# A change to a kernel

A Trainium2 kernel in Tile. Each change is traced through the code before it is run; then its result is given, and at the end why.

## The inputs

From the reference program:

~~~python
D_MODEL = 1024
BATCH = 1
SEQ = 1024
DEPTH = 1
ATTN_WIDTH = D_MODEL // 2
SSM_WIDTH = D_MODEL - ATTN_WIDTH
HEAD_DIM = 64
N_Q_HEADS = ATTN_WIDTH // HEAD_DIM
N_KV_HEADS = 2
Q_PER_KV = N_Q_HEADS // N_KV_HEADS
KV_WIDTH = N_KV_HEADS * HEAD_DIM
WINDOW = 128
BLOCK = 128
SSM_GROUP = 16
N_SSM_GROUPS = SSM_WIDTH // SSM_GROUP
STATE = 64
D_FF = 4 * D_MODEL
IN_WIDTH = ATTN_WIDTH + 2 * KV_WIDTH + SSM_WIDTH
N_MOD = 6
EPS = 1e-6
NEG_INF = -1e30
DT_MIN = 1e-3
DT_MAX = 1e-1
kernel_name = "hymba_swa_s5_sqrelu_adaln"
_drawn_inputs = setup_inputs
def setup_inputs(seed: int = 0) -> dict:
    key = jax.random.key(seed)
    ks = jax.random.split(key, 32)
    f32 = jnp.float32
    def nrm(k, shape, scale):
        return jax.random.normal(k, shape, f32) * scale
    def gain(k, shape):
        return 1.0 + 0.05 * jax.random.normal(k, shape, f32)
    L, G, P, C = DEPTH, N_SSM_GROUPS, STATE, SSM_GROUP
    n_idx = jnp.arange(P, dtype=f32)[None, None, :]
    return {
        "x": nrm(ks[0], (BATCH, SEQ, D_MODEL), 1.0),
        "c": nrm(ks[1], (BATCH, D_MODEL), 1.0),
        "w_ada": nrm(ks[2], (L, D_MODEL, N_MOD * D_MODEL), 0.5 * D_MODEL ** -0.5),
        "b_ada": nrm(ks[3], (L, N_MOD * D_MODEL), 0.02),
        "pre_mix_g": gain(ks[4], (L, D_MODEL)),
        "w_in": nrm(ks[5], (L, D_MODEL, IN_WIDTH), D_MODEL ** -0.5),
        "attn_sinks": nrm(ks[6], (L, N_Q_HEADS), 0.5),
        "lam_re": -0.5 * jnp.exp(0.05 * jax.random.normal(ks[7], (L, G, P), f32)),
        "lam_im": math.pi * n_idx + 0.01 * jax.random.normal(ks[8], (L, G, P), f32),
        "log_dt": jax.random.uniform(ks[9], (L, G), f32, math.log(DT_MIN), math.log(DT_MAX)),
        "b_re": nrm(ks[10], (L, G, P, C), (2.0 * C) ** -0.5),
        "b_im": nrm(ks[11], (L, G, P, C), (2.0 * C) ** -0.5),
        "c_re": nrm(ks[12], (L, G, C, P), (2.0 * P) ** -0.5 * 4.0),
        "c_im": nrm(ks[13], (L, G, C, P), (2.0 * P) ** -0.5 * 4.0),
        "d_skip": nrm(ks[14], (L, SSM_WIDTH), 1.0),
        "w_glu": nrm(ks[15], (L, SSM_WIDTH, SSM_WIDTH), SSM_WIDTH ** -0.5),
        "b_glu": nrm(ks[16], (L, SSM_WIDTH), 0.02),
        "attn_out_g": gain(ks[17], (L, ATTN_WIDTH)),
        "ssm_out_g": gain(ks[18], (L, SSM_WIDTH)),
        "w_out": nrm(ks[19], (L, D_MODEL, D_MODEL), D_MODEL ** -0.5),
        "post_mix_g": gain(ks[20], (L, D_MODEL)),
        "pre_mlp_g": gain(ks[21], (L, D_MODEL)),
        "w_mlp_in": nrm(ks[22], (L, D_MODEL, D_FF), D_MODEL ** -0.5),
        "w_mlp_out": nrm(ks[23], (L, D_FF, D_MODEL), D_FF ** -0.5),
        "post_mlp_g": gain(ks[24], (L, D_MODEL)),
    }
def setup_inputs(seed=0):
    import zlib
    import numpy as np
    out = dict(_drawn_inputs(seed))
    spreads = {}
    factors = {'pre_mix_g': 3.466,
     'attn_sinks': 3.321,
     'lam_re': 8.0,
     'b_glu': 8.0,
     'attn_out_g': 5.806,
     'ssm_out_g': 5.423,
     'post_mix_g': 3.548,
     'pre_mlp_g': 3.499,
     'post_mlp_g': 4.282}
    for name, (base, spread) in spreads.items():
        noise = np.random.default_rng([zlib.crc32(name.encode()), seed]).standard_normal(out[name].shape)
        drawn = base * np.exp(spread * noise) if base else spread * noise
        out[name] = __import__('jax').numpy.asarray(drawn.astype(out[name].dtype))
    for name, factor in factors.items():
        out[name] = (out[name] * factor).astype(out[name].dtype)
    return out
~~~

## The kernel

This version passes the check below. Parts that the changes do not touch are left out, as marked.

~~~python
import math
from contextlib import ExitStack
import concourse.bass as bass
import concourse.tile as tile
from concourse import mybir
from concourse._compat import with_exitstack
from concourse.masks import make_identity
F32 = mybir.dt.float32
F32R = mybir.dt.float32r
BF16 = mybir.dt.bfloat16
AF = mybir.ActivationFunctionType
ALU = mybir.AluOpType
AX = mybir.AxisListType
P = 128
D = 1024
S = 1024
NT = 8
KC = 8
FF = 4096
NF = FF // P
G = 32
CI = 16
NST = 64
W = 512
EPS = 1e-6
BIG = 1e31
SLOPES = [2.0 ** (-(h + 1)) for h in range(8)]
@with_exitstack
def tile_hymba(ctx: ExitStack, tc: tile.TileContext, x, c, w_ada, b_ada, pre_mix_g, w_in,
# ... lines 30 to 33 left out
    V, A, PL, T, SY = nc.vector, nc.scalar, nc.gpsimd, nc.tensor, nc.sync
# ... lines 35 to 38 left out
    cp = ctx.enter_context(tc.tile_pool(name="const", bufs=1))
    sp = ctx.enter_context(tc.tile_pool(name="slots", bufs=1))
    pp = ctx.enter_context(tc.tile_pool(name="psum", bufs=1, space=bass.MemoryType.PSUM))
    dp = ctx.enter_context(tc.tile_pool(name="dram", bufs=1, space=bass.MemoryType.DRAM))
    cnt = [0]
    def nm(s):
        cnt[0] += 1
        return f"{s}_{cnt[0]}"
    def ct(shape, dt, name):
        return cp.tile(shape, dt, tag=name, name=nm(name))
    def slot(tag, shape, dt, name):
        return sp.tile(shape, dt, tag=tag, name=nm(name))
    NBANK = {"A": 4, "B": 2, "C": 1, "D": 1}
    def ps(tag, name="ps"):
        return pp.tile([P, 512], F32, tag=tag, name=nm(name), bufs=NBANK[tag])
    rot = [0]
    def psR(tags, name="pr"):
        rot[0] += 1
        return ps(tags[rot[0] % len(tags)], name)
    def bc(ap, axis, n):
        a = ap.unsqueeze(axis)
        sh = list(a.shape)
        sh[axis] = n
        return a.broadcast_to(sh)
    def f32(ap):
        return ap.bitcast(F32)
    def mm3(ps, lh, ll, rh, rl, first, last):
        T.matmul(ps, lh, rh, start=first, stop=False)
        T.matmul(ps, lh, rl, start=False, stop=False)
        T.matmul(ps, ll, rh, start=False, stop=last)
    def tt(e, o, a, b, op):
        e.tensor_tensor(o, a, b, op=op)
    MUL, ADD, SUB = ALU.mult, ALU.add, ALU.subtract
# ... lines 72 to 74 left out
    ident = ct([P, P], F32, "ident")
# ... lines 76 to 84 left out
    def small_loads():
        vrow = S5[:, 3840:3968]
        A.dma_start(vrow[0:8], pre_mlp_g.rearrange("o (r f) -> (o r) f", f=P))
        A.dma_start(vrow[8:12], b_glu.rearrange("o (r f) -> (o r) f", f=P))
        for kv in range(2):
            A.dma_start(vrow[12:16, kv * 64:kv * 64 + 64],
                        attn_out_g[0].rearrange("(k i d) -> k i d", k=2, i=4)[kv])
        A.dma_start(vrow[16:20], ssm_out_g.rearrange("o (r f) -> (o r) f", f=P))
        A.dma_start(dsk, d_skip[0].rearrange("(g c) -> g c", c=CI))
        A.dma_start(snk, attn_sinks[0].partition_broadcast(P))
# ... lines 95 to 97 left out
    ad = {}
    def pin(ins):
        tc.keep_in_program_order(ins)
    def load_x(j):
        pin(SY.dma_start(xn[j // 4][:, j % 4, :], x[j]))
    def load_k(k):
        ad[k] = []
        for q in range(2):
            a = slot((("S0", "S1"), ("S2", "S3"), ("S6", "G2S"))[k % 3][q], [P, 4, 2, P], F32, "ad")
            for s in range(2):
                pin(SY.dma_start(a[:, :, s, :], w_ada_k[:, 4 * q:4 * q + 4, s, k, :]))
            ad[k].append(a)
    def load_wu(k):
        pin(SY.dma_start(wur[:, k % 2], w_in[k * P:(k + 1) * P, 768:1280]))
# ... lines 112 to 118 left out
    ones = ct([P, P], F32, "ones")
# ... lines 120 to 131 left out
    vps = ps("D")
# ... lines 133 to 135 left out
    A.activation(cact, cT, AF.Tanh, scale=0.5)
    V.tensor_scalar(cact, cact, 0.5, 0.5, op0=MUL, op1=ADD)
# ... lines 138 to 146 left out
    def ada_parts(srcs):
        n = 1
        for d in srcs[0].shape[1:]:
            n *= d
        ap_ = ps("D", "ada")
        for q in range(KC):
            c0 = 32 * (q % 4)
            T.matmul(ap_[c0:c0 + 32, 0:n], cact32[:, q], srcs[q], start=q < 4, stop=q >= 4)
        n_ada[0] += 1
        o = parts_ada[:, n_ada[0] % 2, 0:n]
        A.activation(o, ap_[:, 0:n], AF.Copy)
        return o, ap_[:, 2 * P:2 * P + n]
# ... lines 159 to 164 left out
    def rsqrt(o, i):
        PL.tensor_scalar(o, i, EPS, None, op0=ADD)
        tt(PL, o, o, nhalf[:, 0:1], ALU.pow)
# ... lines 168 to 170 left out
    def params0():
# ... lines 172 to 179 left out
        MAGIC = 12582912.0
# ... lines 181 to 240 left out
    def norm_x(j):
        t = xn[j // 4][:, j % 4, :]
        A.activation(junk, t, AF.Square, scale=1.0 / 32.0, accum_out=ms[:, j:j + 1])
        rsqrt(rr[:, j:j + 1], ms[:, j:j + 1])
        if j != 2:
            V.tensor_scalar(t, t, rr[:, j:j + 1], None, op0=MUL)
        else:
            A.activation(t, t, AF.Copy, scale=rr[:, j:j + 1])
    def w_split(k):
        wr = wur[:, k % 2]
        A.activation(wuh[:, k, :], wr, AF.Copy)
        tt(PL, wul[:, k, :], wr, f32(wuh[:, k, :]), SUB)
# ... lines 253 to 261 left out
    def c_loads():
        for h in range(2):
            src = (c_re, c_im)[h][0]
            pin(SY.dma_start(craw[:, :, 64 * h:64 * h + 64], src.rearrange("(q g) c n -> (g c) q n", q=4)))
# ... lines 266 to 282 left out
    def b_loads():
        for h in range(2):
            src = (b_re, b_im)[h][0]
            pin(SY.dma_start(braw[64 * h:64 * h + 64, 0], src.rearrange("g p c -> p g c")))
# ... lines 287 to 299 left out
    def vecs2():
        small_loads()
        vps = ps("C", "vps")
        T.transpose(vps[:, 0:20], S5[0:20, 3840:3968], ident[0:20, 0:20])
        V.tensor_copy(vt[:, 64:84], vps[:, 0:20])
    Ft = slot("B6", [P, G, P], F32, "F")
    def f_group(qg):
        gs = slice(4 * qg, 4 * qg + 4)
        eq = S5[:, 3072:3584].rearrange("p (g s c) -> p g s c", g=4, s=8)
# ... lines 309 to 316 left out
        for g in range(4):
            T.transpose(fps[:, g * P:(g + 1) * P], eq[:, g].rearrange("p s c -> p (s c)"), ident)
        A.activation(Ft[:, gs].rearrange("p g n -> p (g n)"), fps, AF.Copy)
    G1 = ct([P, KC], F32, "G1")
    sh1 = ct([P, KC], F32, "sh1")
# ... lines 322 to 325 left out
    def u_step(j, k):
        if k == 0:
            ups[j] = ps("A", "u")
        h, o = j // 4, (j % 4) * P
        mm3(ups[j], hh[h][:, k, o:o + P], hl[h][:, k, o:o + P], wuh[:, k, :], wul[:, k, :],
            k == 0, k == KC - 1)
    def h_step(k, h):
        tp = ps("B", "xt")
        for jj in range(4):
            T.transpose(tp[:, jj * P:(jj + 1) * P], xn[h][:, jj, k * P:(k + 1) * P], ident)
        full = hf[:, k % 2]
        A.activation(full, tp, AF.Identity, scale=G1[:, k:k + 1], bias=sh1[:, k:k + 1])
        A.activation(hh[h][:, k, :], full, AF.Copy)
        tt(V, hl[h][:, k, :], full, f32(hh[h][:, k, :]), SUB)
    load_k(1)
    load_k(2)
    for k in range(KC):
# ... lines 343 to 355 left out
        for e in range(2):
            T.matmul(aps[:, e:e + 1], part[:, e * P:(e + 1) * P], sel[:, 0:1], start=True, stop=True)
        V.tensor_scalar(sh1[:, k:k + 1], aps[:, 0:1], bT[:, k:k + 1], None, op0=ADD)
        V.scalar_tensor_tensor(G1[:, k:k + 1], aps[:, 1:2], bsc[:, 0, k:k + 1], g_mix[:, k:k + 1],
                               op0=ADD, op1=MUL)
# ... lines 361 to 377 left out
    w_ada_v = w_ada.rearrange("(k p) n -> k p n", p=P)
    def ada_acc(s, acc, raws):
        for q in range(KC):
            ab = slot(raws[q % len(raws)], [P, D], F32, "adm")
            pin(SY.dma_start(ab, w_ada_v[q, :, s * D:(s + 1) * D]))
            if q == 0:
                V.tensor_scalar(acc, ab, cact[:, 0:1], None, op0=MUL)
            else:
                V.scalar_tensor_tensor(acc, ab, cact[:, q:q + 1], acc, op0=MUL, op1=ADD)
            yield
    def mods2():
        for s in (3, 4):
            acc = slot("G1S", [P, D], F32, "macc")
            yield from ada_acc(s, acc, ("S3", "S6", "S7"))
            mp = ps("D", "mp")
            for k in range(KC):
                T.matmul(mp[:, k:k + 1], acc[:, k * P:(k + 1) * P], ones[:, 0:1], start=True, stop=True)
            if s == 3:
                tt(V, sh2, mp[:, 0:KC], bT[:, 24:32], ADD)
            else:
                tt(V, G2, mp[:, 0:KC], bsc[:, 1], ADD)
                tt(V, G2, G2, g_mlp, MUL)
            yield
    gd5 = dp.tile([P, D], F32, name="gate5")
    g1 = {}
    def gates():
        for s, gain in ((5, post_mlp_g), (2, post_mix_g)):
            acc = slot("G1S", [P, D], F32, "macc")
            yield from ada_acc(s, acc, ("S3", "S7"))
            brow = slot("S3", [1, D], F32, "brow")
            pin(SY.dma_start(brow, b_ada[:, s * D:(s + 1) * D]))
            tt(V, acc[0:1], acc[0:1], brow, ADD)
            gb = slot("S7", [P, D], F32, "gb")
            pin(SY.dma_start(gb, gain[0].partition_broadcast(P)))
            yield
            g = acc if s == 2 else gb
            for h in range(2):
                gp = ps("D", "gp")
                sl = slice(h * 512, h * 512 + 512)
                T.matmul(gp, ones, acc[:, sl], start=True, stop=True)
                tt(V, g[:, sl], gp, gb[:, sl], MUL)
            if s == 5:
                SY.dma_start(gd5, g)
            else:
                g1[0] = g
            yield
    bg = mods2()
    def bg_steps(n):
        for _ in range(n):
            next(bg, None)
    for k in range(KC):
        h_step(k, 1)
        if k % 2 == 0:
            f_group(4 + k // 2)
        bg_steps(2)
    usb = slot("B8", [P, G, 8, CI], F32, "usb")
    for j in range(8):
        if j >= 4:
            for k in range(KC):
                u_step(j, k)
            bg_steps(1)
        A.activation(usb[:, :, 7 - j, :], ups[j].rearrange("p (g c) -> p g c", g=G), AF.Copy)
    U = slot("B9", [P, G, P], F32, "U")
    for qg in range(8):
        tp = psR("AABABAC", "ut")
        for g in range(4):
            T.transpose(tp[:, g * P:(g + 1) * P], usb[:, 4 * qg + g].rearrange("p s c -> p (s c)"), ident)
        A.activation(U[:, 4 * qg:4 * qg + 4].rearrange("p g n -> p (g n)"), tp, AF.Copy)
    cs = slot("G2S", [P, 2, G, 16], F32, "cs")
    R = slot("JK", [P, 512], F32, "R")
    V.tensor_copy(cs[:, 0, :, 0], par[:, 4])
    V.tensor_copy(cs[:, 1, :, 0], par[:, 5])
    m = 1
    while m < 16:
# ... lines 452 to 462 left out
        m *= 2
    V.tensor_scalar(cs[:, 1], cs[:, 1], sgn[:, 0:1], None, op0=MUL)
    tt(V, Bt, cs[:, :, :, 15], bc(rho, 1, 2), MUL)
    Rv = R.rearrange("p (g d) -> p g d", g=G)
# ... lines 467 to 471 left out
    def cs4(v, gs):
        return cs[:, v, gs].unsqueeze(2).broadcast_to([P, 4, 8, 16])
    def gCd(t):
        return t.rearrange("p (g C d) -> p g C d", g=4, C=8)
    for qg in range(8):
        vp, vs = [psR("AABABAC", "vp") for _ in range(2)]
        for g in range(4):
            gg = 4 * qg + g
            for c0, c1, src in ((0, P, 128 * gg - 1),) if gg else ((0, 1, 0), (1, P, 0)):
                rhs = Uf[:, src:src + c1 - c0]
                cols = slice(g * P + c0, g * P + c1)
                T.matmul(vp[:, cols], Ft[:, gg, :], rhs, start=True, stop=True)
                T.matmul(vs[0:64, cols], Ft[:, gg, 64:128], rhs, start=True, stop=True)
                T.matmul(vs[64:128, cols], Ft[:, gg, 0:64], rhs, start=True, stop=True)
        gs = slice(4 * qg, 4 * qg + 4)
        o = Vs[:, :, gs].rearrange("p C g d -> p g C d")
        t = gCd(m2[:, qg % 2])
        tt(V, o, gCd(vp), cs4(0, gs), MUL)
        tt(V, t, gCd(vs), cs4(1, gs), MUL)
# ... lines 491 to 495 left out
    kT = slot("S4", [P, 8, P], F32, "kT")
    vT = slot("S6", [P, 8, P], F32, "vT")
    def scan():
        k1, k2 = m2[:, 0, 0:G], m2[:, 0, G:2 * G]
        for C in range(8):
            if C:
                y, x0 = Vs[:, C - 1, :, 15], Vs[:, C, :, 0]
                tt(V, k1, y, Bt[:, 0], MUL)
                tt(V, k2[0:64], y[64:128], Bt[64:128, 1], MUL)
                tt(V, k2[64:128], y[0:64], Bt[0:64, 1], MUL)
                tt(V, x0, x0, k1, ADD)
                tt(V, x0, x0, k2, ADD)
            blk = Vs[:, C].rearrange("p g d -> p (g d)")
            V.tensor_tensor_scan(blk, R, blk, 0.0, op0=MUL, op1=ADD)
    def tables():
        cst = S5[:, 0:1024].rearrange("p (v g c) -> p v g c", v=2, g=G)
        cps = ps("C", "cps")
        for q in range(4):
            T.transpose(cps[:, q * P:(q + 1) * P], craw[:, q, :], ident)
        V.tensor_scalar(cst[:, 0].rearrange("p g c -> p (g c)"), cps, sgn[:, 0:1], None, op0=MUL)
        A.activation(cst[0:64, 1], cst[64:128, 0], AF.Copy)
        A.activation(cst[64:128, 1], cst[0:64, 0], AF.Copy, scale=-1.0)
        Gs = slot("B6", [P, G, 8, CI], F32, "Gs")
        for qg in range(4):
            tg = S5[:, 3072:3968].rearrange("p (g s c) -> p g s c", g=8, s=7)
            gs = slice(8 * qg, 8 * qg + 8)
            shp = [P, 8, 7, CI]
            pwr = pw[:, 0, 0:7, gs].rearrange("p s g -> p g s").unsqueeze(3).broadcast_to(shp)
            pwi = pw[:, 1, 0:7, gs].rearrange("p s g -> p g s").unsqueeze(3).broadcast_to(shp)
            A.activation(Gs[:, gs, 0], cst[:, 0, gs], AF.Copy)
            tt(V, Gs[:, gs, 1:8], bc(cst[:, 0, gs], 2, 7), pwr, MUL)
            tt(V, tg, bc(cst[:, 1, gs], 2, 7), pwi, MUL)
            tt(V, Gs[:, gs, 1:8], Gs[:, gs, 1:8], tg, ADD)
        Kt = slot("B8", [CI, G, P], F32, "K")
        for b in range(2):
            kp = psR("CB", "kp")
            for r in range(4):
                for q in range(4):
                    gg = 16 * b + 4 * r + q
                    T.matmul(kp[32 * q:32 * q + CI, r * P:(r + 1) * P], bb[:, 0, gg],
                             Gs[:, gg].rearrange("p s c -> p (s c)"), start=True, stop=True)
            for q in range(4):
                A.activation(Kt[:, 16 * b + q:16 * b + 16:4], kp[32 * q:32 * q + CI].rearrange("p (r n) -> p r n", r=4),
                             AF.Copy)
        dps = psR("CB", "dps")
        T.transpose(dps[0:CI, 0:G], dsk, ident[0:G, 0:G])
        dsT = ct([CI, G], F32, "dsT")
        V.tensor_copy(dsT, dps[0:CI, 0:G])
        kd = S5[0:CI, 1536:2048].rearrange("p (g c) -> p g c", g=G)
        tt(V, kd, bc(ident[0:CI, 0:CI], 1, G), bc(dsT, 2, CI), MUL)
        tt(V, Kt[:, :, 0:CI], Kt[:, :, 0:CI], kd, ADD)
        Tt = slot("B7", [P, G, P], F32, "T")
        A.activation(Tt, bc(ident, 1, G), AF.Copy, scale=0.0)
        for s in range(8):
            j = 7 - s
# ... lines 551 to 553 left out
    for m in [4, 5, 0, 1, 2, 3]:
        wr = slot("S0", [P, KC, P], F32, "wr")
        ws = []
        for kh in range(2):
            k4 = slice(4 * kh, 4 * kh + 4)
            if m < 4:
                for kv in range(2):
                    SY.dma_start(wr[:, k4, kv * 64:kv * 64 + 64], w_in_q[:, k4, kv, m, :])
            else:
                SY.dma_start(wr[:, k4, :], w_in_k[:, k4, m - 4, :])
            w_ = slot(("S1", "S2")[kh], [P, 2, 4, P], F32R, "wqk")
            A.activation(w_[:, 0], wr[:, k4], AF.Copy)
            tt(V, w_[:, 1], wr[:, k4], f32(w_[:, 0]), SUB)
            ws.append(w_)
        dst = (qT[:, m] if m < 4 else (kT, vT)[m - 4])
        pq = [ps("A", "pq") for _ in range(2)]
        for k in range(KC):
            w_ = ws[k // 4]
            for h in range(2):
                mm3(pq[h], w_[:, 0, k % 4], w_[:, 1, k % 4], hh[h][:, k, :], hl[h][:, k, :], k == 0, k == KC - 1)
        for h in range(2):
            o = dst.rearrange("p n (j l) -> p j n l", j=8)[:, 4 * h:4 * h + 4]
            A.activation(o, pq[h].rearrange("p (j n l) -> p j n l", j=4, n=8), AF.Copy,
                         scale=0.125 if m < 4 else 1.0)
        if m == 4:
            scan()
        elif m == 5:
            Gs, Tt = tables()
        else:
            bg_steps(6)
    bg_steps(99)
    z = slot("B8", [P, 8, W], F32, "z")
    Gw = slot("S7", [P, 2, 4, P], F32, "Gw")
    m3 = slot("S3", [P, 2, 512], F32, "m3")
    for qg in range(8):
        gs = slice(4 * qg, 4 * qg + 4)
        gw = Gw[:, qg % 2]
        SY.dma_start(gw[0:64], Gs[64:128, gs].rearrange("p g s c -> p g (s c)"))
        SY.dma_start(gw[64:128], Gs[0:64, gs].rearrange("p g s c -> p g (s c)"))
        y = Vs[:, :, gs].rearrange("p C g d -> p g C d")
        t = (m2, m3)[qg % 2]
        for v in range(2):
            tt(V, gCd(t[:, v]), y, cs4(v, gs), MUL)
        yp = psR("CD", "yp")
        for g in range(4):
            gg = 4 * qg + g
            yo = yp[:, g * P:(g + 1) * P]
            T.matmul(yo, U[:, gg, :], Tt[:, gg, :], start=True, stop=False)
            T.matmul(yo, t[:, 0, g * P:(g + 1) * P], Gs[:, gg].rearrange("p s c -> p (s c)"),
                     start=False, stop=False)
            T.matmul(yo, t[:, 1, g * P:(g + 1) * P], gw[:, g], start=False, stop=True)
        A.activation(z[:, :, 64 * qg:64 * qg + 64].rearrange("p i (g o) -> p g i o", g=4),
                     yp.rearrange("p (g i o) -> p g i o", g=4, i=8), AF.Gelu_apprx_tanh)
    zh = slot("B6", [P, 4, S], F32R, "zh")
    zl = slot("B7", [P, 4, S], F32R, "zl")
    for f in range(4):
        for h in range(2):
            tp = psR("CD", "zt")
            for i in range(4):
                T.transpose(tp[:, i * P:(i + 1) * P], z[:, 4 * h + i, f * P:(f + 1) * P], ident)
            sl = slice(h * 512, h * 512 + 512)
            A.activation(zh[:, f, sl], tp, AF.Copy)
            tt(V, zl[:, f, sl], tp, f32(zh[:, f, sl]), SUB)
    hd = [[slot((("B2", "B3"), ("B9", "B4"))[v][h], [P, 2, 4, 512], F32R, "hd") for h in range(2)]
          for v in range(2)]
    AB = slot("B0", [P, 4, 1024], F32, "AB")
    ABf = AB.rearrange("p a b -> p (a b)")
    SB = ABf[:, 0:2064].rearrange("p (u i k) -> p u i k", u=4, i=4)
    Vd = ABf[:, 2064:3088].rearrange("p (n d) -> p n d", n=8)
    PB = slot("B1", [P, 4, 1024], F32, "PB")
    rf = ABf[:, 2064:2320].rearrange("p (h q) -> p h q", h=2)
    tmp = ABf[:, 2320:2576].rearrange("p (h q) -> p h q", h=2)
    dtab = ABf[:, 2576:2832].rearrange("p (h q) -> p h q", h=2)
    tb16 = ABf[:, 3088:3728].bitcast(BF16)
    before = ABf[:, 3728:3856]
    slI = tb16[:, 0:1024].rearrange("p (i q) -> p i q", i=8)
    dt16 = tb16[:, 1024:1280]
    sgb = slot("G2S", [P, 2, 512], F32, "sg")
    PL.iota(rf.rearrange("p h (j l) -> p h j l", j=8), [[-128, 2], [-1, 8], [-8, 16]], base=128,
            channel_multiplier=0, allow_small_or_imprecise_dtypes=True)
    for i in range(8):
        V.tensor_scalar(slI[:, i], ident, -SLOPES[i], None, op0=MUL)
    rc = ct([P, 1], F32, "rc")
    tt(V, tmp[:, 1], rf[:, 1], ident, MUL)
    V.tensor_reduce(rc, tmp[:, 1], axis=AX.X, op=ADD, negate=True)
    V.tensor_scalar(before, rf[:, 1], rc, 0.0, op0=ADD, op1=ALU.is_gt)
    V.tensor_scalar(dtab, rf, rc, None, op0=ADD)
    V.tensor_scalar(tmp, dtab, 0.0, None, op0=ALU.is_lt)
    V.scalar_tensor_tensor(tmp, dtab, 128.0, tmp, op0=ALU.is_ge, op1=ADD)
    V.scalar_tensor_tensor(dt16.rearrange("p (h q) -> p h q", h=2), tmp, BIG, dtab, op0=MUL, op1=ADD)
    Vt = PB[:, 3].rearrange("p (n d) -> p n d", n=8)
    for n in range(0, 8, 4):
        tp = ps("B", "vt")
        for i in range(4):
            T.transpose(tp[:, i * P:(i + 1) * P], vT[:, n + i, :], ident)
        V.tensor_copy(Vt[:, n:n + 4].rearrange("p n d -> p (n d)"), tp)
    tt(PL, Vd[:, 1:8], Vt[:, 0:7], Vt[:, 1:8], SUB)
    ssa = slot("S5", [P, S], F32, "ssa")
    sqb = slot("S7", [P, 2, 512], F32, "sq")
    ssav = ssa.rearrange("p (j n l) -> p j n l", j=8, n=8)
    def unit_heads(t, u):
        return t.rearrange("p (v t i) -> p t v i", v=2, t=2)[:, u % 2]
    def scores(u, hook=None):
        n, i2 = u // 2, u % 2
        k0 = 0 if n else 1
        Sb = SB[:, u % 4]
        st_ = ct([P, 2, 4], F32, f"sm{u % 4}")
        nmx, den = st_[:, 0], st_[:, 1]
        sps = [ps("A", "sc") for _ in range(2)]
        sc = [sps[e // 2][:, 256 * (e % 2) + 128 * k0:256 * (e % 2) + 256] for e in range(4)]
        prev = None
        for i in range(2):
            for t in range(2):
                for kv in range(2):
                    if t == 0:
                        ins = T.matmul(sc[2 * kv + i], slI[:, 4 * kv + 2 * i2 + i], dt16[:, 128 * k0:],
                                       start=True, stop=False)
                    else:
                        ins = T.matmul(sc[2 * kv + i], qT[64 * kv:64 * kv + 64, 2 * i2 + i, n, :],
                                       kT[64 * kv:64 * kv + 64, n - 1 + k0:n + 1, :].rearrange("p n k -> p (n k)"),
                                       start=False, stop=True)
                    if prev is not None:
                        tc.add_manual_dep(ins.ins, prev.ins.name,
                                          mybir.DependencyInfo(mybir.DependencyClass.NoSync, mybir.DependencyReason.DATA),
                                          reason="pairs of row groups")
                    prev = ins
        for kv in range(2):
            o = Sb[:, 2 * kv:2 * kv + 2, 0:P]
            if n:
                V.tensor_reduce(o, sps[kv].rearrange("p (i h k) -> p i k h", i=2, h=2), axis=AX.X, op=ALU.max)
            else:
                A.activation(o, sps[kv].rearrange("p (i k) -> p i k", i=2)[:, :, P:], AF.Copy)
        V.tensor_reduce(nmx, Sb, axis=AX.X, op=ALU.max, negate=True)
        if hook:
            hook()
        for i in range(4):
            A.activation(Sb[:, i], Sb[:, i], AF.Exp, bias=nmx[:, i:i + 1], accum_out=den[:, i:i + 1])
        V.reciprocal(den, den)
        tt(V, Sb[:, :, 0:P], Sb[:, :, 0:P], bc(den, 2, P), MUL)
        if u + 4 < 16:
            sink(u)
    def sink(u):
        A.activation(SB[:, u % 4, :, P].rearrange("p (v i) -> p v i", v=2), unit_heads(snk, u), AF.Copy)
    def probs_t(u):
        Sb = SB[:, u % 4]
        tp = ps("B", "pt")
        for i in range(4):
            T.transpose(tp[:, i * P:(i + 1) * P], Sb[:, i, 0:P], ident)
        A.activation(PB[:, u % 3, 0:512], tp, AF.Copy)
        if u >= 2:
            e_ = u // 2 >= 8
            src = PB[:, u % 3, 0:512] if e_ else tp
            tt(PL if e_ else V, PB[:, u % 3, 512:1024].rearrange("p (i q) -> p i q", i=4),
               src.rearrange("p (i q) -> p i q", i=4), bc(before, 1, 4), MUL)
    def values(n):
        op = ps("A", "pv")
        for u in (2 * n, 2 * n + 1):
            PT = PB[:, u % 3]
            c0 = 256 * (u % 2)
            for e, vs in enumerate((Vt, Vd)[:2 if n else 1]):
                for kv in range(2):
                    T.matmul(op[64 * kv:64 * kv + 64, c0:c0 + 256], vs[:, n, 64 * kv:64 * kv + 64],
                             PT[:, 512 * e + 256 * kv:512 * e + 256 * kv + 256],
                             start=(e == 0), stop=(e == 1 or n == 0))
        ov = op.rearrange("p (i j l) -> p i j l", i=4, j=8)
        for h in range(2):
            js = slice(4 * h, 4 * h + 4)
            oh, ol = [hd[0][h][:, e].rearrange("p k (j n l) -> p k j n l", j=4, n=8)[:, :, :, n, :] for e in range(2)]
            A.activation(oh, ov[:, :, js], AF.Copy)
            tt(V, ol, ov[:, :, js], f32(oh), SUB)
        sq = sqb[:, n % 2].rearrange("p (i q) -> p i q", i=4)
        A.activation(sq.rearrange("p i q -> p (i q)"), op, AF.Square)
        tt(PL, sq[:, 0:2], sq[:, 0:2], sq[:, 2:4], ADD)
        tt(PL, ssav[:, :, n, :], sq[:, 0].rearrange("p (j l) -> p j l", j=8),
           sq[:, 1].rearrange("p (j l) -> p j l", j=8), ADD)
    w_glu_k = w_glu.rearrange("(k p) f -> p k f", p=P)
    wgh = [slot(("S0", "S1")[i], [P, 2, W], F32R, "wgh") for i in range(2)]
    wgl = [slot(("S2", "S6")[i], [P, 2, W], F32R, "wgl") for i in range(2)]
    th = slot("JK", [P, W], F32, "th")
    ssz = ct([P, NT], F32, "ssz")
    ones_r = slot("PW", [1, P], F32R, "ones_r")
    V.tensor_copy(ones_r, ones[0:1])
    wgr = [slot(t, [P, 2, W], F32, "wgr") for t in ("G2S", "S3")]
    for i in range(2):
        SY.dma_start(wgr[i], w_glu_k[:, 2 * i:2 * i + 2, :])
        A.activation(wgh[i], wgr[i], AF.Copy)
        tt(V, wgl[i], wgr[i], f32(wgh[i]), SUB)
    SY.dma_start(th[0:1], b_glu)
    sgb = slot("G2S", [P, 2, W], F32, "sg")
    bgr = slot("S3", [1, 2, W], F32R, "bgr")
    A.activation(bgr[:, 0], th[0:1], AF.Copy)
    tt(V, bgr[:, 1], th[0:1], f32(bgr[:, 0]), SUB)
    def glu(j):
        gp = ps("D", "gl")
        sl = slice(j * P, j * P + P)
        for k in range(4):
            mm3(gp, zh[:, k, sl], zl[:, k, sl], wgh[k // 2][:, k % 2], wgl[k // 2][:, k % 2], k == 0, False)
        for e in range(2):
            T.matmul(gp, ones_r, bgr[:, e], start=False, stop=e == 1)
        A.activation(th, gp, AF.Tanh, scale=0.5)
        sg = sgb[:, j % 2]
        V.scalar_tensor_tensor(sg, th, 1.0, z[:, j], op0=ADD, op1=MUL)
        A.activation(th, sg, AF.Square, scale=0.5 / 32.0, accum_out=ssz[:, j:j + 1])
        tp = ps("C", "gt")
        for f in range(4):
            T.transpose(tp[:, f * P:(f + 1) * P], sg[:, f * P:(f + 1) * P], ident)
        o = slice((j % 4) * P, (j % 4) * P + P)
        hi, lo = [hd[1][j // 4][:, e, :, o] for e in range(2)]
        tv = tp.rearrange("p (f t) -> p f t", f=4)
        A.activation(hi, tv, AF.Copy, scale=0.5)
        V.scalar_tensor_tensor(lo, tv, 0.5, f32(hi), op0=MUL, op1=SUB)
    ra = ct([P, 16], F32, "ra")
    def rms_attn(ss):
        rp = ps("D", "rp")
        o = ra[:, 0:8]
        for j in range(NT):
            T.matmul(rp[:, j:j + 1], ss[:, j * P:(j + 1) * P], ones[:, 0:1], start=True, stop=True)
        V.tensor_scalar(o, rp[:, 0:8], 1.0 / W, EPS, op0=MUL, op1=ADD)
        tt(PL, o, o, nhalf[:, 0:8], ALU.pow)
    def rms_ssm():
        o = ra[:, 8:16]
        V.tensor_scalar(o, ssz, 1024.0 / W, EPS, op0=MUL, op1=ADD)
        tt(PL, o, o, nhalf[:, 0:8], ALU.pow)
    woh, wol, wor = {}, {}, {}
    def wout_load(v, i):
        wr = wor[v, i] = slot(("S0", "S3", "S1", "S2")[i], [P, D], F32, "wor")
        if v == 0:
            for kv in range(2):
                r0 = (kv * 4 + i) * 64
                SY.dma_start(wr[64 * kv:64 * kv + 64, :], w_out[r0:r0 + 64, :])
        else:
            SY.dma_start(wr, w_out[W + i * P:W + (i + 1) * P, :])
    def wout_hi(v, i):
        A.activation(woh[v][:, i, :], wor[v, i], AF.Copy, scale=(g_att, g_ssm)[v][:, i:i + 1])
    def wout_lo(v, i):
        return V.scalar_tensor_tensor(wol[v][:, i, :], wor[v, i], (g_att, g_ssm)[v][:, i:i + 1],
                                      f32(woh[v][:, i, :]), op0=MUL, op1=SUB)
    def wol0():
        wol[0] = slot("B5", [P, 4, D], F32R, "wol")
        for i in range(4):
            pin(wout_lo(0, i))
    def po(j, v, banks, evict):
        h, o = j // 4, (j % 4) * P
        for nh in range(2):
            sl = slice(nh * 512, nh * 512 + 512)
            p_ = psR(banks, "po")
            for i in range(4):
                T.matmul(p_, hd[v][h][:, 0, i, o:o + P], woh[v][:, i, sl], start=i == 0, stop=False)
                T.matmul(p_, hd[v][h][:, 1, i, o:o + P], woh[v][:, i, sl], start=False, stop=False)
            for i in range(4):
                T.matmul(p_, hd[v][h][:, 0, i, o:o + P], wol[v][:, i, sl], start=False, stop=i == 3)
            evict(sl, p_)
    mixd = dp.tile([NT, P, D], F32, name="mixd")
    def po_ssm(j):
        mt = slot(("S6", "G2S")[j % 2], [P, D], F32, "mixs")
        po(j, 1, "CD", lambda sl, p_: A.activation(mt[:, sl], p_, AF.Copy, scale=ra[:, 8 + j:9 + j]))
        SY.dma_start(mixd[j], mt)
    for u in range(4):
        sink(u)
    scores(0)
    scores(1)
    scores(2)
    for n in range(8):
        if n == 6:
            for i in range(4):
                wout_hi(0, i)
        for u in (2 * n, 2 * n + 1):
            if u + 3 < 16:
                scores(u + 3, wol0 if u + 3 == 15 else None)
            probs_t(u)
        values(n)
        if n < 4:
            glu(2 * n)
            glu(2 * n + 1)
        if n == 4:
            rms_ssm()
            woh[1] = slot("B8", [P, 4, D], F32R, "woh")
            wol[1] = slot("B7", [P, 4, D], F32R, "wol")
            woh[0] = slot("B6", [P, 4, D], F32R, "woh")
            for i in range(4):
                wout_load(1, i)
            for i in range(4):
                wout_hi(1, i)
                wout_lo(1, i)
                wout_load(0, i)
        if n >= 5:
            for j in ((0, 1), (2, 3, 4), (5, 6, 7))[n - 5]:
                po_ssm(j)
    hp = [slot(("B0", "B2")[h], [P, 2, 4, 512], F32R, "h2") for h in range(2)]
    hs = [slot(("B1", "B9")[h], [P, 2, 2, 2, 512], F32R, "h2s") for h in range(2)]
    xs = dp.tile([NT, P, D], F32, name="xs")
    m1s = ct([P, 4, NT], F32, "m1s")
    def h2_part(j, mx_):
        h, o = j // 4, (j % 4) * P
        full = slot("S3", [P, KC, P], F32, "h2f")
        for q in range(2):
            tp = psR("BC", "x2t")
            ks = slice(4 * q, 4 * q + 4)
            for i in range(4):
                k = 4 * q + i
                T.transpose(tp[:, i * P:(i + 1) * P], mx_[:, k * P:(k + 1) * P], ident)
            for i in range(4):
                k = 4 * q + i
                if j == NT - 1 and q == 1:
                    V.tensor_scalar(full[:, k], tp[:, i * P:(i + 1) * P], G2[:, k:k + 1], sh2[:, k:k + 1],
                                    op0=MUL, op1=ADD)
                else:
                    A.activation(full[:, k], tp[:, i * P:(i + 1) * P], AF.Identity, scale=G2[:, k:k + 1],
                                 bias=sh2[:, k:k + 1])
            if q == 0:
                src = full[:, ks].rearrange("p (a b) t -> p a b t", a=2)
                hi, lo = [hs[h][:, :, e, :, o:o + P] for e in range(2)]
            else:
                src = full[:, ks]
                hi, lo = [hp[h][:, e, :, o:o + P] for e in range(2)]
            V.tensor_copy(hi, src)
            tt(V, lo, src, f32(hi), SUB)
    junk = slot("JK", [P, D], BF16, "junk")
    g1p = g1[0]
    mx = {}
    def po_attn(j):
        mx[j] = slot(("S6", "S7", "S1")[j % 3], [P, D], F32, "mix")
        SY.dma_start(mx[j], mixd[j])
        po(j, 0, "A", lambda sl, p_: V.scalar_tensor_tensor(mx[j][:, sl], p_, ra[:, j:j + 1], mx[j][:, sl],
                                                            op0=MUL, op1=ADD))
    rms_attn(ssa)
    def rsqrt2(o, i0, i1):
        PL.tensor_scalar(o, i0, i1, EPS, op0=ADD, op1=ADD)
        tt(PL, o, o, nhalf[:, 0:1], ALU.pow)
    def residual(j):
        jc = slice(j, j + 1)
        xin = slot("S4", [P, D], F32, "xin")
        SY.dma_start(xin, x[j])
        mx_ = mx[j]
        if j < NT - 1:
# ... lines 889 to 894 left out
            rsqrt(m1s[:, 3, jc], m1s[:, 2, jc])
            V.tensor_scalar(mx_, xin, m1s[:, 3, jc], None, op0=MUL)
            return
        hv = [slice(0, 512), slice(512, 1024)]
        mg = slot("B8", [P, 4, D], F32, "mg")[:, 0]
        for e, sl in enumerate(hv):
            A.activation(junk[:, sl], mx_[:, sl], AF.Square, scale=1.0 / 32.0, accum_out=mls[:, e:e + 1])
            tt(V, mg[:, sl], mx_[:, sl], g1p[:, sl], MUL)
        rsqrt2(m1s[:, 1, jc], mls[:, 0:1], mls[:, 1:2])
        for e, sl in enumerate(hv):
            V.scalar_tensor_tensor(xin[:, sl], mg[:, sl], m1s[:, 1, jc], xin[:, sl], op0=MUL, op1=ADD)
            A.activation(junk[:, sl], xin[:, sl], AF.Square, scale=1.0 / 32.0, accum_out=mls[:, 2 + e:3 + e])
        SY.dma_start(xs[j], xin)
        rsqrt2(m1s[:, 3, jc], mls[:, 2:3], mls[:, 3:4])
        for sl in hv:
            V.tensor_scalar(mx_[:, sl], xin[:, sl], m1s[:, 3, jc], None, op0=MUL)
    mls = ct([P, 4], F32, "mls")
    for j in range(NT):
# ... lines 913 to 916 left out
    NP_ = NF // 2 - 2
    NPA = NF // 2
    acct = [slot(("B3", "B4", "B5")[h], [P, 2, 4, 512], F32, "facc") for h in range(3)]
    acc = [acct[k // 2][:, k % 2] for k in range(6)]
    w1p = w1.rearrange("(k p) (c f) -> c p k f", p=P, f=2 * P)
    w1c = w1.rearrange("(k p) (c f) -> c p k f", p=P, f=P)
    w2c = w2.rearrange("(c p) (l d) -> c p l d", p=P, l=2)
    def parts(hi, lo, src):
        A.activation(hi, src, AF.Copy)
        tt(V, lo, src, f32(hi), SUB)
    ht = [slot(("B8", "B7")[i], [P, 2, 2, 2, 512], F32R, "h2t") for i in range(2)]
    hb = [hs[0][:, 0], hs[0][:, 1], hs[1][:, 1], ht[0][:, 0], ht[0][:, 1], ht[1][:, 0], ht[1][:, 1]]
    def h_operands():
# ... lines 930 to 941 left out
    RB = 6
# ... lines 943 to 945 left out
    KIND = ("A11", "Qa", "Qa'", "A12", "S3", "S2", "S1", "S4", "Qb", "Qb'", "A22")
    NB = len(KIND)
    ring = dict(made=0, free=-4, done=set())
    def block(m):
        return w1t[(m % RB) // 2][:, m % 2]
    def where(p, kind):
        return NB * (p - 1) + KIND.index(kind)
# ... lines 953 to 973 left out
    def make_ahead():
        while ring["made"] < min(ring["free"] + RB, NB * (NPA - 1)):
            make(ring["made"])
            ring["made"] += 1
    def used(*ms):
        ring["done"].update(ms)
        while ring["free"] in ring["done"]:
            ring["free"] += 1
        make_ahead()
    ft = [slot(t, [P, 2, 512], F32, "f") for t in ("G2S", "S4", "S6", "S7")]
    tmpc = slot("JK", [P, 512], F32, "tmpc")
    def f_blocks(p):
        u_, v_ = ft[2 * (p % 2)], ft[2 * (p % 2) + 1]
        return u_[:, 0], u_[:, 1], v_[:, 0], v_[:, 1]
    def relu2(o):
        A.activation(o, o, AF.Relu)
        A.activation(o, o, AF.Square)
    PROD = {"P1": (0, "A11"), "P2": (1, "A12"), "P3": (2, "S4"), "P4": (3, "A22"), "P5": (4, "S1"),
# ... lines 992 to 1000 left out
                q[st] = ps(tags.get(st, "A"), "fi")
# ... lines 1002 to 1056 left out
                q = ps("A", "fi")
# ... lines 1058 to 1070 left out
    def w2_load(p, name, to):
        j, l = int(name[1]) - 1, int(name[2]) - 1
        SY.dma_start(to, w2c[2 * p + j, :, l, :])
    SEQ = ((0, (0, 1)), (6, (5,)), (1, (0,)), (3, (3,)), (4, (4,)), (5, (1,)), (2, (2,)))
    NS = len(SEQ)
# ... lines 1076 to 1082 left out
        def pt(e, src):
            parts(o[:, e, 0], o[:, e, 1], src)
# ... lines 1085 to 1118 left out
    VIA = ((0, 3), (1, 3), (5, 3), (4, 3), (6, 3), (2, 3), (3, 3))
    seen = set()
    def collect(p_, k, t, n):
        a = acc[n][:, t]
        if (n, t) not in seen:
            seen.add((n, t))
            A.activation(a, p_, AF.Copy)
        elif (k, t) in VIA:
            A.activation(tmpc, p_, AF.Copy)
            tt(PL, a, a, tmpc, ADD)
        else:
            tt(V, a, a, p_, ADD)
    def pair_out(p):
        for i, (k, into) in enumerate(SEQ):
            n = NS * p + i
            convert(n + 2)
            o = ops[n % 3]
            for t in range(4):
                q = psR("BBD", "fo")
                sl = slice(t * P, (t + 1) * P)
                mm3(q, o[:, 0, 0, sl], o[:, 0, 1, sl], o[:, 1, 0], o[:, 1, 1], True, True)
                for n_ in into:
                    collect(q, k, t, n_)
                yield
    def join(t):
        a11, u2, a12, a21, p5, u3 = [acc[n][:, t] for n in range(6)]
        tt(PL, u3, u3, u2, ADD)
        tt(V, a12, a12, u2, ADD)
        tt(V, a12, a12, p5, ADD)
        tt(PL, a21, a21, u3, ADD)
        tt(PL, u3, u3, p5, ADD)
        for j, l, o in ((t, 0, a11), (t, 1, a12), (t + 4, 0, a21), (t + 4, 1, u3)):
            res[j, l] = o
    res = {}
    m2s = ct([P, 4, NT], F32, "m2s")
    def plain(ci, fo, wo):
        p, j = ci // 2, ci % 2
        f_ = f_blocks(p)
        for h in range(2):
            sl = slice(512 * h, 512 * h + 512)
            parts(fo[0][:, sl], fo[1][:, sl], f_[2 * h + j])
            b = ("B11", "B12", "B21", "B22")[2 * j + h]
            parts(wo[0][:, sl], wo[1][:, sl], w2b[b])
            if p + 1 < NPA:
                w2_load(p + 1, b, w2b[b])
        f2s[ci] = (*fo, *wo)
# ... lines 1165 to 1195 left out
    def run(g):
        for _ in g:
            pass
# ... lines 1199 to 1208 left out
    g1 = pair_in(1)
# ... lines 1210 to 1235 left out
_INS = ['x', 'c', 'w_ada', 'b_ada', 'pre_mix_g', 'w_in', 'attn_sinks', 'lam_re', 'lam_im', 'log_dt',
        'b_re', 'b_im', 'c_re', 'c_im', 'd_skip', 'w_glu', 'b_glu', 'attn_out_g', 'ssm_out_g', 'w_out',
        'post_mix_g', 'pre_mlp_g', 'w_mlp_in', 'w_mlp_out', 'post_mlp_g']
_OUTS = [((1, 1024, 1024), 'float32')]
def kernel(**inputs):
# ... lines 1241 to 1247 left out
    for name in _INS:
        a = _np.ascontiguousarray(inputs[name])
        arrays[f"in_{name}_dram"] = a
        args.append(nc.dram_tensor(f"in_{name}_dram", a.shape, _mybir.dt.from_np(a.dtype), kind="ExternalInput").ap())
    for i, (shape, dtype) in enumerate(_OUTS):
        dt = _mybir.dt.from_np(_np.dtype(dtype))
        args.append(nc.dram_tensor(f"out_{i}_dram", shape, dt, kind="ExternalOutput").ap())
# ... lines 1255 to 1260 left out
~~~

## The check

Each version is built for the chip and then run in the instruction-level simulator with its race detector on. The run must end, and the outputs must be finite and agree with the reference within bounds. A version can fail by a data race, a semaphore race, a deadlock, NaN or inf, wrong values, a read of memory that it has not written, or a refusal by the build. The simulator fills memory that was never written with NaN and refuses most reads of bytes that still belong to an earlier tile. Tile gives a tile its slot at its first write; tiles of one tag take their slots in the order in which the code first writes them, while other ready work may be reordered; a deadlock over slots is found when the kernel is built.

## Change 1, to the kernel above

~~~diff
--- before.py
+++ after.py
@@ -400,27 +400,28 @@
             yield
     gd5 = dp.tile([P, D], F32, name="gate5")
     g1 = {}
+    def gate_end(s, acc, gain, tag):
+        brow = slot(tag, [1, D], F32, "brow")
+        SY.dma_start(brow, b_ada[:, s * D:(s + 1) * D])
+        tt(V, acc[0:1], acc[0:1], brow, ADD)
+        gb = slot(tag, [P, D], F32, "gb")
+        SY.dma_start(gb, gain[0].partition_broadcast(P))
+        g = acc if s == 2 else gb
+        for h in range(2):
+            gp = ps("D", "gp")
+            sl = slice(h * 512, h * 512 + 512)
+            T.matmul(gp, ones, acc[:, sl], start=True, stop=True)
+            tt(V, g[:, sl], gp, gb[:, sl], MUL)
+        if s == 5:
+            SY.dma_start(gd5, g)
     def gates():
         for s, gain in ((5, post_mlp_g), (2, post_mix_g)):
             acc = slot("G1S", [P, D], F32, "macc")
             yield from ada_acc(s, acc, ("S3", "S7"))
-            brow = slot("S3", [1, D], F32, "brow")
-            pin(SY.dma_start(brow, b_ada[:, s * D:(s + 1) * D]))
-            tt(V, acc[0:1], acc[0:1], brow, ADD)
-            gb = slot("S7", [P, D], F32, "gb")
-            pin(SY.dma_start(gb, gain[0].partition_broadcast(P)))
-            yield
-            g = acc if s == 2 else gb
-            for h in range(2):
-                gp = ps("D", "gp")
-                sl = slice(h * 512, h * 512 + 512)
-                T.matmul(gp, ones, acc[:, sl], start=True, stop=True)
-                tt(V, g[:, sl], gp, gb[:, sl], MUL)
             if s == 5:
-                SY.dma_start(gd5, g)
-            else:
-                g1[0] = g
-            yield
+                gate_end(s, acc, gain, "S7")
+                yield
+        g1[0] = acc
     bg = mods2()
     def bg_steps(n):
         for _ in range(n):
@@ -585,7 +586,7 @@
     z = slot("B8", [P, 8, W], F32, "z")
     Gw = slot("S7", [P, 2, 4, P], F32, "Gw")
     m3 = slot("S3", [P, 2, 512], F32, "m3")
-    for qg in range(8):
+    def states_out(qg):
         gs = slice(4 * qg, 4 * qg + 4)
         gw = Gw[:, qg % 2]
         SY.dma_start(gw[0:64], Gs[64:128, gs].rearrange("p g s c -> p g (s c)"))
@@ -604,16 +605,15 @@
             T.matmul(yo, t[:, 1, g * P:(g + 1) * P], gw[:, g], start=False, stop=True)
         A.activation(z[:, :, 64 * qg:64 * qg + 64].rearrange("p i (g o) -> p g i o", g=4),
                      yp.rearrange("p (g i o) -> p g i o", g=4, i=8), AF.Gelu_apprx_tanh)
-    zh = slot("B6", [P, 4, S], F32R, "zh")
-    zl = slot("B7", [P, 4, S], F32R, "zl")
-    for f in range(4):
-        for h in range(2):
-            tp = psR("CD", "zt")
-            for i in range(4):
-                T.transpose(tp[:, i * P:(i + 1) * P], z[:, 4 * h + i, f * P:(f + 1) * P], ident)
-            sl = slice(h * 512, h * 512 + 512)
-            A.activation(zh[:, f, sl], tp, AF.Copy)
-            tt(V, zl[:, f, sl], tp, f32(zh[:, f, sl]), SUB)
+    zz = {}
+    def z_parts(f, h):
+        zh, zl = zz["zh"], zz["zl"]
+        tp = psR("CD", "zt")
+        for i in range(4):
+            T.transpose(tp[:, i * P:(i + 1) * P], z[:, 4 * h + i, f * P:(f + 1) * P], ident)
+        sl = slice(h * 512, h * 512 + 512)
+        A.activation(zh[:, f, sl], tp, AF.Copy)
+        tt(V, zl[:, f, sl], tp, f32(zh[:, f, sl]), SUB)
     hd = [[slot((("B2", "B3"), ("B9", "B4"))[v][h], [P, 2, 4, 512], F32R, "hd") for h in range(2)]
           for v in range(2)]
     AB = slot("B0", [P, 4, 1024], F32, "AB")
@@ -727,33 +727,33 @@
         tt(PL, ssav[:, :, n, :], sq[:, 0].rearrange("p (j l) -> p j l", j=8),
            sq[:, 1].rearrange("p (j l) -> p j l", j=8), ADD)
     w_glu_k = w_glu.rearrange("(k p) f -> p k f", p=P)
-    wgh = [slot(("S0", "S1")[i], [P, 2, W], F32R, "wgh") for i in range(2)]
-    wgl = [slot(("S2", "S6")[i], [P, 2, W], F32R, "wgl") for i in range(2)]
     th = slot("JK", [P, W], F32, "th")
     ssz = ct([P, NT], F32, "ssz")
-    ones_r = slot("PW", [1, P], F32R, "ones_r")
-    V.tensor_copy(ones_r, ones[0:1])
-    wgr = [slot(t, [P, 2, W], F32, "wgr") for t in ("G2S", "S3")]
-    for i in range(2):
-        SY.dma_start(wgr[i], w_glu_k[:, 2 * i:2 * i + 2, :])
-        A.activation(wgh[i], wgr[i], AF.Copy)
-        tt(V, wgl[i], wgr[i], f32(wgh[i]), SUB)
-    SY.dma_start(th[0:1], b_glu)
-    sgb = slot("G2S", [P, 2, W], F32, "sg")
-    bgr = slot("S3", [1, 2, W], F32R, "bgr")
-    A.activation(bgr[:, 0], th[0:1], AF.Copy)
-    tt(V, bgr[:, 1], th[0:1], f32(bgr[:, 0]), SUB)
+    gl = {}
+    def glu_w():
+        gl["h"] = [slot(("S0", "S1")[i], [P, 2, W], F32R, "wgh") for i in range(2)]
+        gl["l"] = [slot(("S2", "S6")[i], [P, 2, W], F32R, "wgl") for i in range(2)]
+        gl["b"] = slot("PW", [1, W], F32, "bgr")
+        SY.dma_start(gl["b"], b_glu)
+        for i, t in enumerate(("G2S", "S3")):
+            wr = slot(t, [P, 2, W], F32, "wgr")
+            SY.dma_start(wr, w_glu_k[:, 2 * i:2 * i + 2, :])
+            A.activation(gl["h"][i], wr, AF.Copy)
+            tt(V, gl["l"][i], wr, f32(gl["h"][i]), SUB)
+        gl["sg"] = slot("G2S", [P, 2, W], F32, "sg")
     def glu(j):
         gp = ps("D", "gl")
         sl = slice(j * P, j * P + P)
+        zh, zl = zz["zh"], zz["zl"]
         for k in range(4):
-            mm3(gp, zh[:, k, sl], zl[:, k, sl], wgh[k // 2][:, k % 2], wgl[k // 2][:, k % 2], k == 0, False)
-        for e in range(2):
-            T.matmul(gp, ones_r, bgr[:, e], start=False, stop=e == 1)
+            mm3(gp, zh[:, k, sl], zl[:, k, sl], gl["h"][k // 2][:, k % 2], gl["l"][k // 2][:, k % 2], k == 0, False)
+        T.matmul(gp, ones[0:1], gl["b"], start=False, stop=True)
         A.activation(th, gp, AF.Tanh, scale=0.5)
-        sg = sgb[:, j % 2]
+        sg = gl["sg"][:, j % 2]
         V.scalar_tensor_tensor(sg, th, 1.0, z[:, j], op0=ADD, op1=MUL)
         A.activation(th, sg, AF.Square, scale=0.5 / 32.0, accum_out=ssz[:, j:j + 1])
+    def glu_t(j):
+        sg = gl["sg"][:, j % 2]
         tp = ps("C", "gt")
         for f in range(4):
             T.transpose(tp[:, f * P:(f + 1) * P], sg[:, f * P:(f + 1) * P], ident)
@@ -776,7 +776,7 @@
         tt(PL, o, o, nhalf[:, 0:8], ALU.pow)
     woh, wol, wor = {}, {}, {}
     def wout_load(v, i):
-        wr = wor[v, i] = slot(("S0", "S3", "S1", "S2")[i], [P, D], F32, "wor")
+        wr = wor[v, i] = slot(("S3", "S0", "S1", "S2")[i], [P, D], F32, "wor")
         if v == 0:
             for kv in range(2):
                 r0 = (kv * 4 + i) * 64
@@ -810,35 +810,63 @@
         SY.dma_start(mixd[j], mt)
     for u in range(4):
         sink(u)
-    scores(0)
-    scores(1)
-    scores(2)
-    for n in range(8):
-        if n == 6:
-            for i in range(4):
-                wout_hi(0, i)
-        for u in (2 * n, 2 * n + 1):
-            if u + 3 < 16:
-                scores(u + 3, wol0 if u + 3 == 15 else None)
-            probs_t(u)
-        values(n)
-        if n < 4:
-            glu(2 * n)
-            glu(2 * n + 1)
-        if n == 4:
-            rms_ssm()
-            woh[1] = slot("B8", [P, 4, D], F32R, "woh")
-            wol[1] = slot("B7", [P, 4, D], F32R, "wol")
-            woh[0] = slot("B6", [P, 4, D], F32R, "woh")
-            for i in range(4):
+    class Ordered:
+        matmul = staticmethod(lambda *a, **k: pin(nc.tensor.matmul(*a, **k)))
+        transpose = staticmethod(lambda *a, **k: pin(nc.tensor.transpose(*a, **k)))
+    def glu_w_gate():
+        glu_w()
+        gate_end(2, g1[0], post_mix_g, "S3")
+        wout_load(1, 0)
+        for i in range(4):
+            zz["zh"] = zz.get("zh") or slot("B6", [P, 4, S], F32R, "zh")
+            zz["zl"] = zz.get("zl") or slot("B7", [P, 4, S], F32R, "zl")
+            z_parts(i // 2, i % 2)
+    def heads_w():
+        rms_ssm()
+        woh[1] = slot("B8", [P, 4, D], F32R, "woh")
+        wol[1] = slot("B7", [P, 4, D], F32R, "wol")
+        woh[0] = slot("B6", [P, 4, D], F32R, "woh")
+        for i in range(4):
+            if i:
                 wout_load(1, i)
-            for i in range(4):
-                wout_hi(1, i)
-                wout_lo(1, i)
-                wout_load(0, i)
-        if n >= 5:
-            for j in ((0, 1), (2, 3, 4), (5, 6, 7))[n - 5]:
-                po_ssm(j)
+            wout_hi(1, i)
+            wout_lo(1, i)
+        for i in range(4):
+            wout_load(0, i)
+    def glus(*js):
+        for j in js:
+            glu(j)
+            if j:
+                glu_t(j - 1)
+    T = Ordered
+    beside = {
+        6: glu_w_gate,
+        7: lambda: [z_parts(i // 2, i % 2) for i in range(4, 8)],
+        8: lambda: glus(0, 1),
+        9: lambda: glus(2, 3),
+        10: lambda: glus(4, 5),
+        11: lambda: [glus(6, 7), glu_t(7), heads_w()],
+        13: lambda: po_ssm(0),
+        14: lambda: [wout_hi(0, i) for i in range(4)] + [po_ssm(1)],
+        15: lambda: po_ssm(2),
+    }
+    for u in range(3):
+        scores(u)
+        if u < 2:
+            states_out(u)
+    for u in range(16):
+        if u + 3 < 16:
+            scores(u + 3, wol0 if u + 3 == 15 else None)
+        probs_t(u)
+        if u < 6:
+            states_out(u + 2)
+        elif u in beside:
+            beside[u]()
+        if u % 2:
+            values(u // 2)
+    for j in range(3, 8):
+        po_ssm(j)
+    T = nc.tensor
     hp = [slot(("B0", "B2")[h], [P, 2, 4, 512], F32R, "h2") for h in range(2)]
     hs = [slot(("B1", "B9")[h], [P, 2, 2, 2, 512], F32R, "h2s") for h in range(2)]
     xs = dp.tile([NT, P, D], F32, name="xs")
~~~

### Trace

1. The hunks, in order.
- `gates()`: the gate tail moves to `gate_end(s, acc, gain, tag)`. `brow` and `gb` both take one tag (S7 for s=5, S3 for s=2) and their loads are no longer pinned. For s=2 only `g1[0] = acc` (G1S) remains.
- The states loop becomes `states_out(qg)`, using Gw (S7), m3 (S3), cs (G2S), z (B8) and banks C/D.
- The zh/zl loop becomes `z_parts(f, h)`, with the tiles in `zz` (B6, B7).
- GLU weights move into `glu_w()` (S0, S1, S2, S6, PW, G2S, S3). The bias becomes one fp32 K=1 matmul, and `glu_t` is split off.
- `wout_load`: tags S0 and S3 swap for i=0 and 1.
- The attention loop now runs over u, with a `beside` table, `glu_w_gate`, `heads_w`, `glus`, and `T = Ordered`.

2. Gate tail, s=5. `ada_acc` leaves its last product in `acc`. `brow` in S7 is loaded, read by the add, and only then is `gb` first written in S7. The gate overwrites `gb`, and `SY.dma_start(gd5, g)` reads it before the s=2 pass takes S7 for q=1. Each tile's last reader precedes the next tile's first write in code order, so S7 poses no cycle here.

3. Gate tail, s=2. `g1[0] = acc` runs when the generator is exhausted by `bg_steps(99)`, before the attention loop. `gate_end(2, g1[0], post_mix_g, "S3")` at u=6 supplies the bias, the sum over partitions and the gain. `g = acc`, so `g1p = g1[0]` later sees the finished gate. How `bg` passes from `mods2` to `gates` lies in left-out lines. For h=0 the matmul reads columns 0–511 and then the Vector multiply rewrites them; h=1 reads only 512–1023. No stale half results.

4. `T = Ordered`. The nested functions see the rebound local T. `pin` returns None, so in `scores` `ins` is None. Does `ins.ins` then raise? The line is guarded by `if prev is not None`, and `prev = ins` stays None, so the manual dependency is never reached. Pinning gives the same order instead. Harmless.

5. `states_out` against other users of its slots. scores(0), states_out(0), scores(1), states_out(1), scores(2); then u=0 gives states_out(2), u=5 gives states_out(7). G2S, S3, B6 and B7 get their next tiles at u=6 in `glu_w_gate`, after states_out(7). S7 differs: `sqb` is S7 and `values(0)` at u=1 first writes it, while Gw still serves states_out(4..7). The Square therefore waits until states_out(7) is done.

6. Does that wait close a cycle? The Square also holds `op`, a bank of tag A (4 banks). Before states_out(7), values(0) and values(1) hold two banks. scores(5) to scores(8) need two each, released by their Vector readers, so two banks suffice if slots come from whichever is free. PE never waits for the Square along that path, and other ready Scalar work may be reordered ahead of it. With free-pool allocation this ends; it is a possible deadlock only if the banks were taken strictly in turn.

7. z parts and GLU. z_parts(0,0) to (1,1) at u=6 and (2,0) to (3,1) at u=7 write all of zh, zl before glu(0) at u=8. `sg` has two halves: glu(0), glu(1), glu_t(0), then glu(2) rewrites half 0, then glu_t(1). glu(7) writes half 1 after glu_t(5), and glu_t(6), glu_t(7) follow. Each half is read before reuse. `T.matmul(gp, ones[0:1], gl["b"], ...)` has K=1, M=128, N=512, fp32, a full bank; it adds onto mm3's group, whose first matmul has start. The Trainium skill's PSUM page says a matmul without first_mm accumulates where the bit is set, which mm3 ensured.

8. `wout_load(1, 0)` at u=6 uses S3 after `gb`'s last read, and `heads_w` at u=11 skips i=0. S0, S1, S2 follow the last GLU reads. For i=0..3 `wout_hi(1, i)` precedes `wout_lo(1, i)`, so weight set 1 is in order. `wout_load(0, i)` follows for all four. For set 0 `heads_w` stops there: `woh[0] = slot("B6", ...)` is only a tile call, with no write.

9. Who writes woh[0], and when is it read? The writer is `wout_hi(0, i)`, now in `beside[14]`. The reader is `wout_lo(0, i)` through `f32(woh[0][:, i, :])`, called by `wol0`. The hook is passed by `scores(u + 3, wol0 if u + 3 == 15 else None)`, so it fires at u=12. At u=12 there is no `beside` entry, and u=13 holds only `po_ssm(0)`. Formerly `wout_hi(0, i)` ran at the top of n=6, ahead of the u=12 hook.

10. By hand: u=11, woh[0] created, unwritten, its B6 last holding zh. u=12, scores(15) calls wol0: four subtractions read woh[0][:, 0..3], 4 KiB per partition each. u=14, Scalar writes those bytes for the first time. Dependencies follow program order, so the earlier read has no write to wait for, and the later write can at most wait for the read. Nothing reorders the write ahead. `wor[0, i]` itself is loaded by then, and no other line writes woh[0].

11. The rest: po_ssm(0) at u=13 needs woh[1], wol[1], `ra` columns 8–15 and hd[1], all written by u=11. The evicting `mt` tiles take S6 and G2S after wgl and sg are done. po_ssm(3..7) follow the loop. No further fault shows there.

12. Weighing: the read of woh[0] before its only write holds on every schedule. The tile has no slot by a write at that point and its bytes are still zh's or unwritten, which the simulator refuses. The S7/tag A wait is only possible and would show at build as a deadlock; a build that cannot place the unwritten tile is another rival ending. The forecast is a failure by a read of memory the tile has never written.

Verdict before the run: it reads memory that it has not written, or goes out of bounds (chance of passing: 4 in 100).

### Result

The version read memory that it had not written, or went out of bounds.

~~~text
RuntimeError: Attempt to read data for sbuf tensor woh_338_2684 (id: 171) accessed memory that's potentially conflicting with
  - zh_288_2261 (line 50, id: 162)
~~~

## Trying a fix

Steps 9 and 10 found this: woh_338_2684 is woh[0], read by the `wol0` hook before `wout_hi(0, i)` in `beside[14]` writes it, and zh_288_2261 is B6's earlier tile. The repair can put that write between `heads_w()` and `scores(15)`; u=11's `beside` entry is such a place.

~~~diff
--- before.py
+++ after.py
@@ -846,7 +846,7 @@
         9: lambda: glus(2, 3),
         10: lambda: glus(4, 5),
-        11: lambda: [glus(6, 7), glu_t(7), heads_w()],
+        11: lambda: [glus(6, 7), glu_t(7), heads_w()] + [wout_hi(0, i) for i in range(4)],
         13: lambda: po_ssm(0),
-        14: lambda: [wout_hi(0, i) for i in range(4)] + [po_ssm(1)],
+        14: lambda: po_ssm(1),
         15: lambda: po_ssm(2),
     }
~~~

The list's first half runs `heads_w()` before the four `wout_hi(0, i)`, so the tile exists, `wor[0, i]` is loaded and zh's last read in `glu(7)` is past. `wol0` at u=12 then reads written bytes. Only `values(5)` separates the new place from the old kernel's, and no tile is added, so a slot cycle is unlikely. A fault later than u=12 could have been hidden by the first one. Chance of passing: 86 in 100.

The patched version passed the check.

The patched version, not run on a chip, passed the check: each `wout_lo(0, i)` read now follows its write, which cures the fault. It gives up placing the four `wout_hi(0, i)` beside `po_ssm(1)`; by the code order, not run, the head of `wol0` would serve too. "Only `values(5)` separates the new place from the old kernel's" is short: there `po_ssm(0)` and `po_ssm(1)` stood between as well. No run tested the change's hunks singly.

## Why change 1 failed

The deciding rule comes from the check: most reads of bytes still owned by an earlier tile are refused, and a tile gets its slot at its first write, not at the tile call. Before the change, `if n == 6:` put `wout_hi(0, i)` ahead of `scores(15, ...)`.

A chip would be harmed too, by the code (not run): `wol[0]` would be the scaled weight minus zh's leftover bytes, and nothing later rewrites it before `po_attn` multiplies by it.

The trace in hindsight. The forecast was right. Steps 9 and 10 decided it, the first by placing the writer at u=14 and the reader at u=12, the second by putting zh in B6.

Step 3 is false on the printed counts: "when the generator is exhausted by `bg_steps(99)`". `gates` now yields 8+1+8=17 times, and four `bg_steps(6)` calls give 24 steps first, so the eighteenth sets `g1[0]`, unless left-out lines queue other work. How `bg` becomes `gates` is left out, as that step said.

Step 6's possible deadlock over S7 and tag A is settled for the build: the patched version keeps `states_out` and `values` as they were, and passes. Step 12's rival, a build refusal, did not come.

To carry over. When a loop is regrouped and a producer call moves into a table of steps, list every consumer hidden in a hook or callback and compare step numbers: a tile call alone writes nothing, so its first reader must follow its first writer in code order.
